# Second token group's input-norm row sums moved from the Vector to the Scalar engine, with retimed norm, projection and top-k steps in the main loop

A Trainium2 kernel in raw Bass, reviewed for correctness before it was run.

## The reference

~~~python
import math
import jax, jax.numpy as jnp
from jax import lax
import numpy as np
D_MODEL = 1024
BATCH = 1
SEQ = 512
DEPTH = 1
SB_HEADS = 8
SB_HEAD_DIM = 64
SB_WIDTH = SB_HEADS * SB_HEAD_DIM
SB_BLOCK = 128
GDN_HEADS = 4
GDN_HEAD_DIM = 128
GDN_WIDTH = GDN_HEADS * GDN_HEAD_DIM
GDN_CONV = 4
GDN_CHUNK = 64
D_MIX = SB_WIDTH + GDN_WIDTH
D_IN = 3 * SB_WIDTH + 4 * GDN_WIDTH + 2 * GDN_HEADS
PEER_HEADS = 8
PEER_NKEYS = 128
PEER_EXPERTS = PEER_NKEYS * PEER_NKEYS
PEER_DKEY = 256
PEER_HALF = PEER_DKEY // 2
PEER_TOPK = 16
PEER_TOKEN_BLOCK = 128
EPS = 1e-6
kernel_name = 'hybrid_stickbreak_gdn_peer'
def rms_norm(x, g):
    xf = x.astype(jnp.float32)
    y = xf * lax.rsqrt(jnp.mean(xf * xf, axis=-1, keepdims=True) + EPS)
    return (y * g.astype(jnp.float32)).astype(x.dtype)
def l2_normalize(x):
    return x * lax.rsqrt(jnp.sum(x * x, axis=-1, keepdims=True) + EPS)
def stick_breaking_attention(q, k, v):
    dtype = v.dtype
    q, k, v = (t.astype(jnp.float32) for t in (q, k, v))
    seq, head_dim = q.shape[2], q.shape[3]
    scale = head_dim ** -0.5
    outs = []
    for blk in range(seq // SB_BLOCK):
        start, end = blk * SB_BLOCK, (blk + 1) * SB_BLOCK
        z = jnp.einsum('bhqd,bhkd->bhqk', q[:, :, start:end], k[:, :, :end]) * scale
        causal = jnp.arange(end)[None, :] < (start + jnp.arange(SB_BLOCK))[:, None]
        log_keep = jnp.where(causal, jax.nn.log_sigmoid(-z), 0.0)
        rest = lax.cumsum(log_keep, axis=3, reverse=True) - log_keep
        weights = jnp.where(causal, jnp.exp(jax.nn.log_sigmoid(z) + rest), 0.0)
        outs.append(jnp.einsum('bhqk,bhkd->bhqd', weights, v[:, :, :end]))
    return jnp.concatenate(outs, axis=2).astype(dtype)
def causal_depthwise_conv(x, w):
    width, seq = w.shape[0], x.shape[1]
    xp = jnp.pad(x, ((0, 0), (width - 1, 0), (0, 0)))
    return sum(w[i] * xp[:, i:i + seq] for i in range(width))
def gated_delta_rule_chunked(q, k, v, g, beta):
    bsz, heads, seq, dk = q.shape
    dv = v.shape[-1]
    c = GDN_CHUNK
    n = seq // c
    q, k, v = (t.reshape(bsz, heads, n, c, -1) for t in (q, k, v))
    g = g.reshape(bsz, heads, n, c)
    beta = beta.reshape(bsz, heads, n, c)
    gc = lax.cumsum(g, axis=3)
    lower_incl = jnp.tril(jnp.ones((c, c), dtype=bool))
    lower_strict = jnp.tril(jnp.ones((c, c), dtype=bool), -1)
    diff = gc[..., :, None] - gc[..., None, :]
    decay_in = jnp.exp(jnp.where(lower_incl, diff, -jnp.inf))
    k_beta = k * beta[..., None]
    a_mat = jnp.where(lower_strict, jnp.einsum('bhnid,bhnjd->bhnij', k_beta, k) * decay_in, 0.0)
    eye = jnp.eye(c, dtype=q.dtype)
    t_inv = lax.linalg.triangular_solve(a_mat + eye, jnp.broadcast_to(eye, a_mat.shape),
                                        left_side=True, lower=True, unit_diagonal=True)
    u = jnp.einsum('bhnij,bhnjd->bhnid', t_inv, v * beta[..., None])
    w = jnp.einsum('bhnij,bhnjd->bhnid', t_inv, k_beta * jnp.exp(gc)[..., None])
    attn_intra = jnp.where(lower_incl, jnp.einsum('bhnid,bhnjd->bhnij', q, k) * decay_in, 0.0)
    q_dec = q * jnp.exp(gc)[..., None]
    k_dec = k * jnp.exp(gc[..., -1:] - gc)[..., None]
    chunk_decay = jnp.exp(gc[..., -1])
    def step(state, inp):
        q_c, k_c, u_c, w_c, a_c, d_c = inp
        v_new = u_c - jnp.einsum('bhcd,bhde->bhce', w_c, state)
        o_c = jnp.einsum('bhcd,bhde->bhce', q_c, state) + jnp.einsum('bhij,bhje->bhie', a_c, v_new)
        state = state * d_c[..., None, None] + jnp.einsum('bhcd,bhce->bhde', k_c, v_new)
        return state, o_c
    xs = tuple(jnp.moveaxis(t, 2, 0) for t in (q_dec, k_dec, u, w, attn_intra, chunk_decay))
    state0 = jnp.zeros((bsz, heads, dk, dv), dtype=q.dtype)
    _, o = lax.scan(step, state0, xs)
    return jnp.moveaxis(o, 0, 2).reshape(bsz, heads, seq, dv)
def gated_deltanet(qkv, z, a, b, conv_w, a_log, dt_bias, out_g):
    bsz, seq, _ = qkv.shape
    dtype = qkv.dtype
    f32 = jnp.float32
    qkv = jax.nn.silu(causal_depthwise_conv(qkv.astype(f32), conv_w.astype(f32)))
    qkv = qkv.reshape(bsz, seq, 3, GDN_HEADS, GDN_HEAD_DIM).transpose(2, 0, 3, 1, 4)
    q = l2_normalize(qkv[0]) * GDN_HEAD_DIM ** -0.5
    k = l2_normalize(qkv[1])
    v = qkv[2]
    beta = jax.nn.sigmoid(b.astype(f32)).transpose(0, 2, 1)
    g = (-jnp.exp(a_log.astype(f32)) * jax.nn.softplus(a.astype(f32) + dt_bias.astype(f32))).transpose(0, 2, 1)
    o = gated_delta_rule_chunked(q, k, v, g, beta)
    o = rms_norm(o.transpose(0, 2, 1, 3), out_g) * jax.nn.silu(
        z.astype(f32).reshape(bsz, seq, GDN_HEADS, GDN_HEAD_DIM))
    return o.reshape(bsz, seq, GDN_WIDTH).astype(dtype)
def peer_ffn(h, w_q, keys1, keys2, u_tab, v_tab):
    bsz, seq, d = h.shape
    tokens = bsz * seq
    hf = h.reshape(tokens, d)
    q = (hf @ w_q).astype(jnp.float32).reshape(tokens, PEER_HEADS, 2, PEER_HALF)
    s1 = jnp.einsum('thd,hnd->thn', q[:, :, 0], keys1.astype(jnp.float32))
    s2 = jnp.einsum('thd,hnd->thn', q[:, :, 1], keys2.astype(jnp.float32))
    v1, i1 = lax.top_k(s1, PEER_TOPK)
    v2, i2 = lax.top_k(s2, PEER_TOPK)
    cand_score = (v1[..., :, None] + v2[..., None, :]).reshape(tokens, PEER_HEADS, PEER_TOPK * PEER_TOPK)
    cand_id = (i1[..., :, None] * PEER_NKEYS + i2[..., None, :]).reshape(tokens, PEER_HEADS, PEER_TOPK * PEER_TOPK)
    top_score, pos = lax.top_k(cand_score, PEER_TOPK)
    expert_id = jnp.take_along_axis(cand_id, pos, axis=-1)
    gate = jax.nn.softmax(top_score, axis=-1)
    n_blocks = tokens // PEER_TOKEN_BLOCK
    sel = PEER_HEADS * PEER_TOPK
    xs = (hf.reshape(n_blocks, PEER_TOKEN_BLOCK, d),
          expert_id.reshape(n_blocks, PEER_TOKEN_BLOCK, sel),
          gate.reshape(n_blocks, PEER_TOKEN_BLOCK, sel))
    def block(args):
        xb, idb, gb = args
        u_sel = u_tab[idb].astype(jnp.float32)
        act = jax.nn.gelu(jnp.einsum('tkd,td->tk', u_sel, xb.astype(jnp.float32)), approximate=False)
        return jnp.einsum('tk,tkd->td', gb * act, v_tab[idb].astype(jnp.float32))
    y = lax.map(block, xs)
    return y.reshape(bsz, seq, d).astype(h.dtype)
def hybrid_layer(x, norm1_g, w_in, sb_q_norm_g, sb_k_norm_g, sb_out_norm_g, gdn_conv_w, gdn_a_log,
                 gdn_dt_bias, gdn_out_norm_g, w_out, norm2_g, peer_w_q, peer_keys1, peer_keys2,
                 peer_u, peer_v):
    bsz, seq, _ = x.shape
    h = rms_norm(x, norm1_g)
    proj = h @ w_in
    o1 = 3 * SB_WIDTH
    o2 = o1 + 3 * GDN_WIDTH
    o3 = o2 + GDN_WIDTH
    sb = proj[..., :o1].reshape(bsz, seq, 3, SB_HEADS, SB_HEAD_DIM)
    gdn_qkv = proj[..., o1:o2]
    gdn_z = proj[..., o2:o3]
    gdn_a = proj[..., o3:o3 + GDN_HEADS]
    gdn_b = proj[..., o3 + GDN_HEADS:]
    q = rms_norm(sb[:, :, 0], sb_q_norm_g).transpose(0, 2, 1, 3)
    k = rms_norm(sb[:, :, 1], sb_k_norm_g).transpose(0, 2, 1, 3)
    v = sb[:, :, 2].transpose(0, 2, 1, 3)
    sb_o = stick_breaking_attention(q, k, v).transpose(0, 2, 1, 3)
    sb_o = rms_norm(sb_o, sb_out_norm_g).reshape(bsz, seq, SB_WIDTH)
    gdn_o = gated_deltanet(gdn_qkv, gdn_z, gdn_a, gdn_b, gdn_conv_w, gdn_a_log, gdn_dt_bias, gdn_out_norm_g)
    x = x + jnp.concatenate([sb_o, gdn_o], axis=-1) @ w_out
    x = x + peer_ffn(rms_norm(x, norm2_g), peer_w_q, peer_keys1, peer_keys2, peer_u, peer_v)
    return x
def setup_inputs(seed: int = 0) -> dict:
    key = jax.random.key(seed)
    ks = jax.random.split(key, 17)
    f32 = jnp.float32
    L = DEPTH
    def nrm(k, shape, scale):
        return jax.random.normal(k, shape, f32) * scale
    def gain(k, shape):
        return 1.0 + 0.02 * jax.random.normal(k, shape, f32)
    dt = jnp.exp(jax.random.uniform(ks[8], (L, GDN_HEADS), f32, math.log(1e-3), math.log(1e-1)))
    return {
        'x': jax.random.normal(ks[0], (BATCH, SEQ, D_MODEL), f32),
        'norm1_g': gain(ks[1], (L, D_MODEL)),
        'w_in': nrm(ks[2], (L, D_MODEL, D_IN), D_MODEL ** -0.5),
        'sb_q_norm_g': gain(ks[3], (L, SB_HEAD_DIM)),
        'sb_k_norm_g': gain(ks[4], (L, SB_HEAD_DIM)),
        'sb_out_norm_g': gain(ks[5], (L, SB_HEAD_DIM)),
        'gdn_conv_w': nrm(ks[6], (L, GDN_CONV, 3 * GDN_WIDTH), GDN_CONV ** -0.5),
        'gdn_a_log': jnp.log(jax.random.uniform(ks[7], (L, GDN_HEADS), f32, 1.0, 16.0)),
        'gdn_dt_bias': dt + jnp.log(-jnp.expm1(-dt)),
        'gdn_out_norm_g': gain(ks[9], (L, GDN_HEAD_DIM)),
        'w_out': nrm(ks[10], (L, D_MIX, D_MODEL), D_MIX ** -0.5),
        'norm2_g': gain(ks[11], (L, D_MODEL)),
        'peer_w_q': nrm(ks[12], (L, D_MODEL, PEER_HEADS * PEER_DKEY), D_MODEL ** -0.5),
        'peer_keys1': nrm(ks[13], (L, PEER_HEADS, PEER_NKEYS, PEER_HALF), PEER_HALF ** -0.5),
        'peer_keys2': nrm(ks[14], (L, PEER_HEADS, PEER_NKEYS, PEER_HALF), PEER_HALF ** -0.5),
        'peer_u': nrm(ks[15], (L, PEER_EXPERTS, D_MODEL), D_MODEL ** -0.5),
        'peer_v': nrm(ks[16], (L, PEER_EXPERTS, D_MODEL), PEER_TOPK ** -0.5),
    }
def reference(x, norm1_g, w_in, sb_q_norm_g, sb_k_norm_g, sb_out_norm_g, gdn_conv_w, gdn_a_log,
              gdn_dt_bias, gdn_out_norm_g, w_out, norm2_g, peer_w_q, peer_keys1, peer_keys2,
              peer_u, peer_v):
    for layer in range(DEPTH):
        x = hybrid_layer(x, norm1_g[layer], w_in[layer], sb_q_norm_g[layer], sb_k_norm_g[layer],
                         sb_out_norm_g[layer], gdn_conv_w[layer], gdn_a_log[layer], gdn_dt_bias[layer],
                         gdn_out_norm_g[layer], w_out[layer], norm2_g[layer], peer_w_q[layer],
                         peer_keys1[layer], peer_keys2[layer], peer_u[layer], peer_v[layer])
    return x
_drawn_inputs = setup_inputs
def setup_inputs(seed=0):
    import zlib
    import numpy as np
    out = dict(_drawn_inputs(seed))
    spreads = {}
    factors = {'sb_q_norm_g': 5.552,
     'sb_k_norm_g': 6.448,
     'sb_out_norm_g': 3.399,
     'gdn_out_norm_g': 15.256,
     'norm2_g': 13.034}
    for name, (base, spread) in spreads.items():
        noise = np.random.default_rng([zlib.crc32(name.encode()), seed]).standard_normal(out[name].shape)
        drawn = base * np.exp(spread * noise) if base else spread * noise
        out[name] = __import__('jax').numpy.asarray(drawn.astype(out[name].dtype))
    for name, factor in factors.items():
        out[name] = (out[name] * factor).astype(out[name].dtype)
    return out
~~~

## The kernel before

This version passed the check below.

Parts that the change does not touch are left out, as marked.

~~~python
import math
from contextlib import ExitStack
import concourse.bass as bass
from concourse import mybir
ALU = mybir.AluOpType
ACT = mybir.ActivationFunctionType
AX = mybir.AxisListType
F32 = mybir.dt.float32
I32 = mybir.dt.int32
U32 = mybir.dt.uint32
P = 128
D = 1024
T = 512
NT = T // P
DC = D // P
SBH, SBD = 8, 64
SBW = SBH * SBD
GH, GD = 4, 128
GW = GH * GD
CONV = 4
EPS = 1e-6
COL_GQ, COL_Z = 3 * SBW, 3 * SBW + 3 * GW
COL_AB = COL_Z + GW
PH, NKEYS, HALF, TOPK = 8, 128, 128, 16
NS = 2 * PH
SEL = PH * TOPK
NEG = -1.0e30
LOWEST = -3.0e38
NL = 7
KB = 256
GT = 2
NG = NT // GT
TG = GT * P
BLOCK_COL = {"gq": COL_GQ, "gk": COL_GQ + GW, "gv": COL_GQ + 2 * GW, "z": COL_Z,
             "sq": 0, "sk": SBW, "sv": 2 * SBW}
CHANNELS = ("gq", "gk", "gv")
BLOCKS = [["gk", "gq", "gv", "z", "sk", "sq", "sv"], ["sk", "sq", "sv", "gk", "gq", "gv", "z"]]
WCOLS = 256
NBLK = 2 * len(BLOCKS[0])
NUNIT = 2 * NBLK
WRING = [3, 2]
AT_ONCE = [4, 2, 1, 1]
def step_heads(t, i):
    n = AT_ONCE[t]
    return [i % 2 + 2 * (hh + n * (i // 2)) for hh in range(n)]
UH = 2
UK = UH * TOPK
NQ = P // UK
LAG = UK + 4
UNITS = NT * PH // UH
ZG, ZW = 36, 32
CHOOSE_AT, CHOOSE_EVERY = SEL - 15, 14
CHOSEN = {(i - 1) * SEL + CHOOSE_AT + CHOOSE_EVERY * h: (i, h) for i in range(1, NT) for h in range(PH)}
CHOSEN.update({n: (0, h) for h, n in enumerate([0, 1] + [24 + CHOOSE_EVERY * h for h in range(PH - 2)])})
PARTS = 3
PART_AT = {n + part: (i, h, part) for n, (i, h) in CHOSEN.items() for part in range(PARTS)}
SOFT = {n + 2: (i * PH + h) // UH for n, (i, h) in CHOSEN.items() if h % UH == UH - 1}
def spread(main, extra):
    out, j = [], 0
    for i, m in enumerate(main):
        out.append(m)
        want = len(extra) * (i + 1) // len(main)
        out += extra[j:want]
        j = want
    return out
def unit(g, u):
    b, k = divmod(u, 2)
    return BLOCKS[g][b // 2], b % 2, k
def unit_of(g, name, part, k):
    return 4 * BLOCKS[g].index(name) + 2 * part + k
def inverse(t):
    return [("bc", t, 0), ("kk", t, 0)] + [(kind, t, lv) for lv in range(NL) for kind in ("x", "y")]
def recur(t):
    return [("nw", t, 0), ("vn", t, 0), ("os", t, 0), ("on", t, 0)]
def stick(tiles, ahead):
    steps = [(t, i) for t in tiles for i in range(SBH // AT_ONCE[t])]
    out = []
    for k in range(len(steps) + ahead + 1):
        for kind, behind in (("z", 0), ("r", ahead), ("o", ahead + 1), ("sp", 1)):
            if 0 <= k - behind < len(steps):
                out.append((kind,) + steps[k - behind])
    return out
STICKS = [step[1:] for tiles in ([0, 1], [2, 3]) for step in stick(tiles, 2) if step[0] == "z"]
def route(t):
    return [("h2T", t, 0), ("h2T", t, 1), ("q", t, 0), ("q", t, 1), ("s", t, 0), ("q", t, 2), ("s", t, 1),
            ("q", t, 3), ("s", t, 2), ("s", t, 3)]
def first_group():
    after = {0: [("ga", 0, 0)], 1: [("silu", 0, 0), ("ga", 0, 1)], 4: [("silu", 0, 3), ("sqr", 0, 0)],
             5: [("ss", 0, 0), ("silu", 0, 4), ("ga", 0, 2)], 8: [("silu", 0, 7), ("sqr", 0, 1)],
             9: [("ss", 0, 1), ("silu", 0, 8)],
             10: [("silu", 0, 9), ("qk", 0, 0), ("qk", 1, 0)], 13: [("mv", 0, 0)], 14: [("mv", 1, 0), ("mk", 0, 0)],
             15: [("mk", 1, 0)], 18: [("sn", 0, 1)], 19: [("sn", 1, 1)], 20: [("sback", 0, 1)],
             21: [("sback", 1, 1)], 22: [("sn", 0, 0)], 23: [("sn", 1, 0)], 24: [("sback", 0, 0)], 25: [("sback", 1, 0)]}
    head, late = [], []
    for u in range(NUNIT):
        at = head if u <= 5 else late
        at.append(("proj", 0, u))
        at += after[u] if u in after else [("silu", 0, u - 1)] if 1 <= u <= 12 else []
    chains = []
    for a, b in zip(inverse(0), inverse(1)):
        chains += [a, b]
    out = [("xsc", 0, 0)] + [("ht", 0, i) for i in range(DC)] + head + spread(late, chains)
    out += [("z", 0, 0), ("z", 0, 1), ("nw", 0, 0), ("sp", 0, 0), ("r", 0, 0), ("vn", 0, 0), ("sp", 0, 1), ("r", 0, 1), ("o", 0, 0), ("os", 0, 0),
            ("o", 0, 1), ("on", 0, 0), ("osn", 0, 0), ("z", 1, 0), ("z", 1, 1), ("nw", 1, 0), ("mix", 0, 1),
            ("sp", 1, 0), ("r", 1, 0), ("vn", 1, 0), ("mix", 0, 0), ("sp", 1, 1), ("r", 1, 1), ("o", 1, 0), ("wo", 0, 0), ("z", 1, 2), ("o", 1, 1),
            ("add", 0, 0), ("wo", 0, 1), ("sp", 1, 2), ("r", 1, 2), ("add", 0, 1), ("n2", 0, 0), ("z", 1, 3), ("os", 1, 0), ("o", 1, 2),
            ("sp", 1, 3), ("r", 1, 3)]
    out += route(0)[:2] + [("o", 1, 3), ("on", 1, 0), ("osn", 1, 0), ("q", 0, 0), ("mix", 1, 1), ("mix", 1, 0), ("s", 0, 0),
                           ("wo", 1, 0), ("choose", 0, 0), ("wo", 1, 1), ("add", 1, 0), ("add", 1, 1), ("n2", 1, 0),
                           ("q", 0, 1), ("s", 0, 1), ("q", 0, 2), ("s", 0, 2), ("q", 0, 3), ("s", 0, 3)]
    return out + route(1)
def second_group():
    out = [("ht", 1, i) for i in range(DC)]
    norms = {3: ("sn", 2, 1), 5: ("sback", 2, 1), 6: ("sback", 3, 1), 7: ("sn", 2, 0), 9: ("sback", 2, 0), 10: ("sback", 3, 0)}
    for u in range(12):
        out.append(("proj", 1, u))
        if u in norms:
            out.append(norms[u])
    out += stick([2, 3], 2) + [("osn", 2, 0), ("ga", 1, 0)]
    for u in range(12, NUNIT):
        out.append(("proj", 1, u))
        if 13 <= u <= 24:
            out.append(("silu", 1, u - 1))
        out += {13: [("ga", 1, 1)], 16: [("sqr", 1, 0)], 17: [("ss", 1, 0)], 18: [("ga", 1, 2)], 20: [("sqr", 1, 1)],
                21: [("ss", 1, 1)]}.get(u, [])
    cost = {"ht": 0.4, "proj": 1.5, "silu": 0.0, "sp": 0.5, "r": 0.5, "ga": 0.5, "sqr": 0.0, "ss": 0.7, "x": 0.8, "y": 0.8, "add": 0.8, "sn": 0.9, "sback": 0.6, "o": 0.5, "bc": 1.2,
            "kk": 0.8, "qk": 0.8, "mk": 0.6, "mv": 0.6, "nw": 0.8, "os": 1.2, "on": 1.2, "mix": 0.6, "wo": 2.0}
    return [(step, cost.get(step[0], 1.0)) for step in out]
SCALE_AT, BEGIN = 18, 20
DELTA = 140
LEVELS = DELTA + 8
RECUR = LEVELS + 4 * NL
MIXED = RECUR + 20
END = MIXED + 14
def delta_places():
    a, b = GT, GT + 1
    out = [(DELTA, ("bc", a, 0)), (DELTA + 1, ("bc", b, 0)), (DELTA + 2, ("kk", a, 0)), (DELTA + 3, ("kk", b, 0)),
           (DELTA + 4, ("qk", a, 0)), (DELTA + 5, ("qk", b, 0)), (DELTA + 6, ("mv", a, 0)), (DELTA + 7, ("mk", a, 0))]
    for lv in range(NL):
        out += [(LEVELS + 4 * lv + 2 * k, (kind, t, lv)) for k, kind in enumerate("xy") for t in (a, b)]
    n = RECUR
    out += [(n, ("nw", a, 0)), (n + 2, ("vn", a, 0)), (n + 4, ("os", a, 0)), (n + 5, ("mv", b, 0)), (n + 5, ("mk", b, 0)),
            (n + 6, ("on", a, 0)), (n + 8, ("nw", b, 0)), (n + 9, ("mix", a, 0)), (n + 10, ("vn", b, 0)), (n + 11, ("mix", a, 1)),
            (n + 12, ("os", b, 0)), (n + 14, ("on", b, 0))]
    n = MIXED
    return out + [(n, ("wo", a, 0)), (n + 2, ("add", a, 0)), (n + 4, ("wo", a, 1)), (n + 6, ("add", a, 1)), (n + 6, ("mix", b, 0)),
                  (n + 7, ("mix", b, 1)), (n + 8, ("wo", b, 0)), (n + 10, ("add", b, 0)), (n + 12, ("wo", b, 1)), (n + 14, ("add", b, 1))]
def places():
    at = {}
    steps = second_group()
    at.setdefault(SCALE_AT, []).append(("xsc", 1, 0))
    total, done = sum(c for _, c in steps), 0.0
    for step, c in steps:
        at.setdefault(BEGIN + int(done / total * (DELTA - BEGIN)), []).append(step)
        done += c
    for n, step in delta_places():
        at.setdefault(n, []).append(step)
    at.setdefault(END + 1, []).append(("n2", 2, 0))
    for j, step in enumerate(route(2)):
        at.setdefault(END + 9 + 3 * j, []).append(step)
    at.setdefault(2 * SEL + 64, []).append(("n2", 3, 0))
    for j, step in enumerate(route(3)):
# ... lines 163 to 186 left out
def layer_kernel(nc, x, norm1_g, w_in, w_ab, sb_q_norm_g, sb_k_norm_g, sb_out_norm_g, gdn_conv_w, gdn_a_log,
# ... lines 188 to 193 left out
    BEFORE, AT = first_group(), places()
    ORDER = BEFORE + [step for n in sorted(AT) for step in AT[n]]
# ... lines 196 to 202 left out
    BEFORE_USES = {b: max(n for step, (bb, n) in USE.items() if bb == b) for b in (4, 5, 6, 7)}
    UNITS_DONE = [step for step in ORDER if step[0] == "proj" and unit(step[1], step[2])[0] in CHANNELS]
    NORMED = [step for step in ORDER if step[0] == "sn"]
    with ExitStack() as ctx:
        def sb(name, shape, dt=F32):
            return ctx.enter_context(nc.sbuf_tensor(name, shape, dt))
        def sem(name):
            return ctx.enter_context(nc.semaphore(name))
# ... lines 211 to 221 left out
        S = at(189, GH, P)
# ... lines 223 to 265 left out
        UB, VB = 8, 8
        TAIL = NT * SEL - UK
# ... lines 268 to 302 left out
        psum = ctx.enter_context(nc.psum_tensor("psum", [P, 8, 512], F32))
# ... lines 304 to 355 left out
        def _(sp):
            def w_block(g, b):
                block_ = BLOCK_COL[BLOCKS[g][b // 2]] // WCOLS + b % 2
                slot = b % WRING[g]
                if b >= WRING[g]:
                    sp.wait_ge(*filled("proj", g, 2 * (b - WRING[g]) + 1))
                sp.dma_start(wbuf[g][slot], w_in[block_]).then_inc(w_block_in[g][slot], 16)
            for t in range(GT):
                sp.dma_start(xs[:, t], x_d[:, t]).then_inc(x_in[t], 16)
            w_block(0, 0)
            sp.dma_start(g1c[:], norm1_g).then_inc(s["g1_in"], 16)
# ... lines 367 to 377 left out
            for c in range(5):
                sp.dma_start(w_out_s[0][c], w_out_d[:, c]).then_inc(s["wout_in"], 16)
            sp.wait_ge(*filled("proj", 0, NUNIT - 1))
            sp.wait_ge(*filled("sback", 1, 0))
            for c in range(DC):
                sp.dma_start(w_q_s[0][c], w_q_d[:, c]).then_inc(s["wq_in"], 16)
# ... lines 384 to 389 left out
            for t in range(GT, NT):
                sp.dma_start(xs[:, t], x_d[:, t]).then_inc(x_in[t], 16)
            sp.wait_ge(*filled("q", 1, 3))
            for b in range(NBLK):
                w_block(1, b)
            sp.wait_ge(*filled("ss", 1, 1))
            sp.dma_start(w_out_s[1][2], w_out_d[:, 2]).then_inc(s["wout_in"], 16)
            for t in range(GT, NT):
# ... lines 398 to 410 left out
            for c in (0, 1, 2, 6):
                sp.dma_start(w_q_s[1][c], w_q_d[:, c]).then_inc(s["wq_in"], 16)
            sp.wait_ge(*filled("mix", 3, 1))
            sp.dma_start(keysT, keys_t[0].rearrange("a d n -> d a n")).then_inc(s["keys_in"], 16)
            sp.wait_ge(*filled("wo", 3, 1))
            for c in (3, 4, 5, 7):
                sp.dma_start(w_q_s[1][c], w_q_d[:, c]).then_inc(s["wq_in"], 16)
            for i in range(NT):
                sp.wait_ge(s["y_out"], i + 1)
                for q in range(NQ):
                    sp.dma_start(out_d[q * UK:(q + 1) * UK, i], xs[q::NQ, i]).then_inc(s["stored"], 16)
            sp.wait_ge(s["stored"], 16 * NQ * NT)
        @block.gpsimd
# ... lines 424 to 494 left out
        def _(pe):
# ... lines 496 to 515 left out
            def gate_steps(g, i):
# ... lines 517 to 526 left out
                elif i == 2:
# ... lines 528 to 533 left out
                    pe.matmul(ps[:, n:2 * n], tri_gt[:], gall, start=True, stop=True)
                    pe.matmul(ps[:, 2 * n:3 * n], ones[:], gall, start=True, stop=True).then_inc(filled("ga", g, 2)[0], 1)
            def attention(kind, t, i):
                n, w = STICKS.index((t, i)), AT_ONCE[t] * P
                width = (t + 1) * w
                g = t // GT
                if kind == "z":
                    ps = claim("z", t, i)
                    if i == 0:
                        pe.wait_ge(s["consts"], 1)
                        for tt in range(g * GT, t + 1):
                            pe.wait_ge(*read("sback", tt, 1))
                        pe.wait_ge(*read("sback", t, 0))
                    pe.matmul(ps[:, t * w:width], ident[:], sb_mask.unsqueeze(1).to_broadcast([P, AT_ONCE[t], P]),
                              start=True, stop=False, skip_group_check=True)
# ... lines 549 to 565 left out
                else:
                    ps = claim("o", t, i)
                    if i == 0:
                        for u in range(unit_of(g, "sv", 0, 0), unit_of(g, "sv", 1, 1) + 1):
                            pe.wait_ge(*read("proj", g, u))
                    pe.wait_ge(*read("z", t, i))
                    for hh, h in enumerate(step_heads(t, i)):
# ... lines 573 to 576 left out
            def delta(kind, t, i):
# ... lines 578 to 581 left out
                if kind == "bc":
                    pe.wait_ge(s["gate_dve"], 3 * g + 3)
                    a, b = claim("bc", t), claim("bc", t, 0, 1)
                    for h in range(GH):
                        mm = pe.matmul(a[:, cols[h]], g_[:, t, h:h + 1].to_broadcast([P, P]), tri_le[:], start=True, stop=True)
                    mm.then_inc(filled("bc", t)[0], 1)
                    for h in range(GH):
                        mm = pe.matmul(b[:, cols[h]], brs[:, t, h:h + 1].to_broadcast([P, P]), ident[:], start=True, stop=True)
                    mm.then_inc(filled("bc", t, 0, 1)[0], 1)
                elif kind == "kk":
                    a = claim("kk", t)
                    pe.wait_ge(*read("bc", t, 0, 1))
                    for h in range(GH):
                        mm = pe.matmul(a[:, cols[h]], gkT[g][:, h, tile_], kbT[t][:, h], start=True, stop=True)
# ... lines 596 to 665 left out
            def step_(kind, t, i):
                if kind == "ht":
                    ps = claim("ht", t, i)
                    pe.wait_ge(s["diag_rdy"], t + 1)
                    for k in range(GT):
                        mm = pe.matmul(ps[:, k * P:(k + 1) * P], xs[:, GT * t + k, i * P:(i + 1) * P], diag[t][:, k], start=True, stop=True)
                    mm.then_inc(filled("ht", t, i)[0], 1)
                elif kind == "proj":
                    project(t, i)
                elif kind == "ga":
                    gate_steps(t, i)
                elif kind == "ss":
                    ps = claim("ss", t, i)
                    pe.wait_ge(s["gsq_rdy"], 2 * t + i + 1)
                    for k in range(GT):
                        for h in range(GH):
                            mm = pe.matmul(ps[:, k * GH + h:k * GH + h + 1], gsq[t][:, h, k * P:(k + 1) * P], ones[:, 0:1],
                                           start=True, stop=True)
                    mm.then_inc(filled("ss", t, i)[0], 1)
                elif kind == "sback":
                    ps = claim("sback", t, i)
                    pe.wait_ge(s["snorm"], NORMED.index(("sn", min(t, GT), i)) + 1)
                    for c in range(SBH // 2):
                        mm = pe.transpose(ps[:, c * P:(c + 1) * P], stage["sk" if i else "sq"][t // GT][:, t % GT, c * P:(c + 1) * P],
                                          ident[:])
                    mm.then_inc(filled("sback", t, i)[0], 1)
                elif kind in ("z", "r", "o"):
                    attention(kind, t, i)
                elif kind == "mix":
# ... lines 695 to 699 left out
                    for c in range(4):
                        src = (og if i else osb)[t // GT][:, t % GT, c * P:(c + 1) * P]
                        mm = pe.transpose(ps[:, c * P:(c + 1) * P], src, ident[:])
                    mm.then_inc(filled("mix", t, i)[0], 1)
                elif kind == "wo":
                    ps = claim("wo", t, i)
                    for a in range(2):
                        pe.wait_ge(*read("mix", t, a))
                    if i == 0:
                        pe.wait_ge(s["wout_in"], 16 * DC * (t // GT + 1))
# ... lines 710 to 779 left out
        def _(act):
            def gate_steps(g, i):
# ... lines 782 to 792 left out
                elif i == 2:
                    act.wait_ge(*filled("ga", g, 2))
                    act.preload_act_table_set("natural_log_exp_and_others")
                    sums = bank_for("ga", g, 2)[:, 0:3 * GT * GH].rearrange("p (a t h) -> p a t h", a=3, t=GT)
                    act.mul(ngc[:, tiles], sums[:, 0], -1.0)
                    act.activation(egc[:, tiles], sums[:, 0], ACT.Exp)
                    act.activation(ekd[:, tiles], sums[:, 1], ACT.Exp)
                    act.activation(etot[:, tiles], sums[:, 2], ACT.Exp).then_inc(read("ga", g, 2)[0], 1)
                    act.wait_ge(s["rs_rdy"], 2 * g + 1)
                    act.activation(lnrs[:, tiles], rs_k[:, tiles], ACT.Ln).then_inc(s["gate_act"], 1)
            def projected(g, u):
                name, part, k = unit(g, u)
                ps = bank_for("proj", g, u)[:, 0:TG]
                act.wait_ge(*filled("proj", g, u))
                if name in CHANNELS:
                    n = UNITS_DONE.index(("proj", g, u))
# ... lines 809 to 813 left out
                else:
                    dst = sv[g] if name == "sv" else stage[name][g]
                    ins = act.copy(dst[:, k, part * WCOLS:(part + 1) * WCOLS], ps)
                ins.then_inc(read("proj", g, u)[0], 1)
            def silu(g, u):
                name, part, k = unit(g, u)
                n = UNITS_DONE.index(("proj", g, u))
                act.wait_ge(s["conv_done"], n + 1)
                dst = {"gk": gkT, "gq": gqT, "gv": gvT}[name][g][:, 2 * part + k]
                act.activation(dst, conv[g][n % 2], ACT.Silu).then_inc(s["silu_done"], 1)
            def attention(kind, t, i):
                n, g = STICKS.index((t, i)), t // GT
                width = (t + 1) * AT_ONCE[t] * P
                if kind == "z":
                    e = ez[g][n % 2][:, 0:width]
                    if n == 0:
                        act.preload_act_table_set("natural_log_exp_and_others")
                    act.wait_ge(*filled("z", t, i))
                    if n >= 2:
                        act.wait_ge(s["sp_rdy"], n - 1)
                    act.activation(e, bank_for("z", t, i)[:, 0:width], ACT.Abs)
                    act.drain()
                    act.activation(e, e, ACT.Exp, scale=-1.0)
                    act.drain()
                    act.activation(e, e, ACT.Ln, bias=1.0).then_inc(s["l_rdy"], 1)
                elif kind == "r":
                    act.wait_ge(s["r_ps"], n + 1)
                    if n >= 2:
                        act.wait_ge(*filled("o", *STICKS[n - 2]))
                    act.activation(wts[g][n % 2][:, 0:width], bank_for("z", t, i)[:, 0:width], ACT.Exp).then_inc(read("z", t, i)[0], 1)
                else:
                    hs, n = step_heads(t, i), AT_ONCE[t]
                    act.wait_ge(*filled("o", t, i))
                    act.copy(osb[g][:, t % GT].rearrange("p (h d) -> p h d", d=SBD)[:, hs[0]:hs[-1] + 1:2],
                             bank_for("o", t, i)[:, 0:n * SBD].rearrange("p (h d) -> p h d", d=SBD)).then_inc(read("o", t, i)[0], 1)
            def step_(kind, t, i):
                g = t // GT
                if kind == "xsc" and t == 0:
                    act.wait_ge(x_in[1], 16)
                    act.activation(junk[0][1], xs[:, 1], ACT.Square, accum_out=xss[:, 1:2]).then_inc(s["xss_rdy"], 1)
                elif kind == "ht":
                    if t == 0 and i == 0:
                        act.wait_ge(s["g1_in"], 16)
                    act.wait_ge(*filled("ht", t, i))
                    act.activation(hT[t][:, i], bank_for("ht", t, i)[:, 0:TG], ACT.Copy, scale=g1c[:, i:i + 1]).then_inc(read("ht", t, i)[0], 1)
                elif kind == "proj":
                    projected(t, i)
                elif kind == "silu":
                    silu(t, i)
                elif kind == "ga":
                    gate_steps(t, i)
                elif kind == "sqr":
                    act.drain()
                    if i:
                        act.wait_ge(*filled("ss", t, 0))
                    act.activation(gsq[t], (gqT if i else gkT)[t], ACT.Square).then_inc(s["gsq_rdy"], 1)
                elif kind == "sn":
                    n = NORMED.index(("sn", t, i))
                    if n:
                        act.wait_ge(s["snorm"], n)
                    act.drain()
                    rows_of = stage["sk" if i else "sq"][g]
                    if g:
                        act.activation(squares[g], rows_of, ACT.Square).then_inc(s["sq_rdy"], 1)
                    else:
                        act.activation(squares[g][:, t], rows_of[:, t], ACT.Square).then_inc(s["sq_rdy"], 1)
                elif kind == "sback":
                    act.wait_ge(*filled("sback", t, i))
                    act.activation((skT if i else sqT)[g][:, :, t % GT * P:(t % GT + 1) * P], heads(bank_for("sback", t, i)), ACT.Copy,
                                   scale=sgc[:, i:i + 1]).then_inc(read("sback", t, i)[0], 1)
                elif kind in ("z", "r", "o"):
                    attention(kind, t, i)
                elif kind == "bc":
                    act.wait_ge(*filled("bc", t))
                    if t == 3:
                        for i in range(SBH // AT_ONCE[3]):
                            act.wait_ge(*filled("o", 3, i))
                    act.activation(qdT[t], heads(bank_for("bc", t)), ACT.Exp).then_inc(s["qd_rdy"], 1)
                    act.wait_ge(*read("bc", t))
                    for h in range(GH):
                        ins = act.activation(decT[t][:, h], decT[t][:, h], ACT.Exp, bias=ngc[:, t, h:h + 1])
                    ins.then_inc(s["dec_rdy"], 1)
                elif kind == "mk":
                    act.wait_ge(s["gate_dve"], 3 * g + 3)
                    act.wait_ge(*filled("mk", t))
                    ps = heads(bank_for("mk", t))
                    for h in range(GH):
                        act.activation(kd[t][:, h], ps[:, h], ACT.Copy, scale=ekd[:, t, h:h + 1])
                        ins = act.activation(kbe[t][:, h], ps[:, h], ACT.Copy, scale=nbe[:, t, h:h + 1])
                    ins.then_inc(read("mk", t)[0], 1)
                elif kind == "mv":
                    act.wait_ge(s["gate_dve"], 3 * g + 2)
                    act.wait_ge(*filled("mv", t))
                    for h in range(GH):
                        ins = act.activation(vb[t][:, h], heads(bank_for("mv", t))[:, h], ACT.Copy, scale=beta[:, t, h:h + 1])
                    ins.then_inc(read("mv", t)[0], 1)
                elif kind in ("nw", "vn"):
                    act.wait_ge(*filled(kind, t))
# ... lines 912 to 918 left out
                elif kind == "osn":
                    act.drain()
                    act.activation(osb_sq[t], osb[g] if t >= GT else osb[g][:, t], ACT.Square).then_inc(s["osq_rdy"], 1)
                elif kind == "mix":
                    act.wait_ge(*filled("mix", t, i))
                    if t == 3 and i == 0:
                        act.wait_ge(*filled("wo", 2, 1))
                    gain = ggc[:] if i else sgc[:, 2:3]
                    act.activation(mixT[t][:, 4 * i:4 * i + 4], heads(bank_for("mix", t, i)), ACT.Copy, scale=gain
                                   ).then_inc(read("mix", t, i)[0], 1)
                elif kind == "h2T":
                    act.wait_ge(*filled("h2T", t, i))
# ... lines 931 to 933 left out
                elif kind == "q":
                    act.wait_ge(*filled("q", t, i))
                    if t >= 2:
                        act.wait_ge(s["picked"], (t - 1) * PH)
                    act.copy(qs[t % 2][:, 4 * i:4 * i + 4], heads(bank_for("q", t, i))).then_inc(read("q", t, i)[0], 1)
                elif kind == "s":
# ... lines 940 to 947 left out
            def finish(i):
                act.wait_ge(s["v_free"], SEL * (i + 1))
                for half in range(2):
                    ins = act.copy(xs[:, i, half * 512:(half + 1) * 512], bank[6 + half])
                ins.then_inc(s["y_out"], 1)
            def load_h2(i):
                act.wait_ge(s["h2_rdy"], i + 1)
# ... lines 955 to 959 left out
                for half in range(2):
                    ins = act.copy(bank[4 + half], h2[:, half * 512:(half + 1) * 512])
                ins.then_inc(s["h2p_rdy"], 1)
            def gelu(k):
                c = slice(k % (SEL // UK) * UK, (k % (SEL // UK) + 1) * UK)
# ... lines 965 to 969 left out
                i, c = divmod(n, SEL)
                if i and c == 0 and i < NT:
                    load_h2(i)
                if n and n % UK == 0:
                    gelu(n // UK - 1)
                    act.preload_act_table_set("natural_log_exp_and_others")
                if i and c == LAG:
                    finish(i - 1)
                if n in SOFT:
                    soft(SOFT[n])
                for step in AT.get(n, []):
                    step_(*step)
            finish(NT - 1)
        @block.vector
        def _(dve):
            def rsqrt(dst, v, n, add):
                t = st[:, 2, 0:dst.shape[-1]]
                w = st[:, 1, 0:dst.shape[-1]]
                dve.tensor_scalar(w, v, n, add, ALU.mult, ALU.add)
                dve.drain()
                dve.tensor_scalar(dst.bitcast(I32), w.bitcast(I32), 1, None, ALU.arith_shift_right)
                dve.drain()
                dve.tensor_scalar(dst.bitcast(I32), dst.bitcast(I32), -1.0, float(0x5F3759DF), ALU.mult, ALU.add)
                dve.drain()
                for _ in range(3):
                    dve.tensor_tensor(t, dst, dst, ALU.mult)
                    dve.drain()
                    dve.scalar_tensor_tensor(t, t, -0.5, w, ALU.mult, ALU.mult)
                    dve.drain()
                    dve.scalar_tensor_tensor(dst, t, 1.5, dst, ALU.add, ALU.mult)
                    dve.drain()
            def scale_x(g):
                n = GT * g
                for k in range(GT if g else 1):
                    dve.wait_ge(x_in[n + k], 16)
                    dve.tensor_tensor_reduce(junk[g][k], xs[:, n + k], xs[:, n + k], 1.0, 0.0, ALU.mult, ALU.add,
                                             xss[:, n + k:n + k + 1])
                if g == 0:
                    dve.wait_ge(s["xss_rdy"], 1)
                dve.drain()
                rsqrt(xsc[:, n:n + GT], xss[:, n:n + GT], 1.0 / D, EPS)
                if g == 0:
                    dve.wait_ge(s["ident_rdy"], 1)
                else:
                    for i in range(2):
                        dve.wait_ge(*filled("mix", 1, i))
                for k in range(GT):
                    ins = dve.tensor_scalar(diag[g][:, k], ident[:], xsc[:, n + k:n + k + 1], None, ALU.mult)
                ins.then_inc(s["diag_rdy"], 1)
            def conv_unit(g, u):
                name, part, k = unit(g, u)
                n = UNITS_DONE.index(("proj", g, u))
                ch = CHANNELS.index(name) * GH + 2 * part + k
                if n == 0:
                    dve.wait_ge(s["consts"], 1)
                    dve.wait_ge(s["par_in"], 16 * len(pars))
                r, c, w = raw[g][n % 2], conv[g][n % 2], cwc[:, ch]
                dve.wait_ge(*read("proj", g, u))
                dve.tensor_copy(r[:, 0:CONV - 1], halo[:, ch])
                if n >= 2:
                    dve.wait_ge(s["silu_done"], n - 1)
                dve.drain()
                dve.tensor_scalar(c, r[:, 0:TG], w[:, 0:1], None, ALU.mult)
                if g == 0:
                    dve.tensor_copy(halo[:, ch], r[:, TG:TG + CONV - 1])
                for j in range(1, CONV):
                    dve.drain()
                    ins = dve.scalar_tensor_tensor(c, r[:, j:j + TG], w[:, j:j + 1], c, ALU.mult, ALU.add)
                ins.then_inc(s["conv_done"], 1)
            def gate_steps(g, i):
                tiles = of(g)
                if i == 0:
                    dve.wait_ge(*filled("ga", g, 0))
                    dve.wait_ge(s["par_in"], 16 * len(pars))
                    ps = bank_for("ga", g, 0)[:, 0:GT * 2 * GH].rearrange("p (t c) -> p t c", t=GT)
                    dve.tensor_copy(ab[:, tiles], ps).then_inc(read("ga", g, 0)[0], 1)
                    dve.drain()
                    dve.tensor_tensor(gt1[:, tiles], ab[:, tiles, 0:GH], abc[:, GH:].unsqueeze(1).to_broadcast([P, GT, GH]), ALU.add)
# ... lines 1048 to 1071 left out
            def lengths(g, i):
                n = GT * GH
                dve.wait_ge(*filled("ss", g, i))
                dve.drain()
                dve.tensor_copy(st[:, 3, 0:n], bank_for("ss", g, i)[:, 0:n]).then_inc(read("ss", g, i)[0], 1)
                dve.drain()
                dst = (rq if i else rs_k)[:, of(g)].rearrange("p t h -> p (t h)")
# ... lines 1079 to 1100 left out
            def attention(t, i):
# ... lines 1102 to 1105 left out
                if n >= 2:
                    dve.wait_ge(s["r_ps"], n - 1)
                dve.scalar_tensor_tensor(sp_[g][n % 2][:, 0:width], z, 0.0, e, ALU.max, ALU.add).then_inc(s["sp_rdy"], 1)
            def delta(kind, t, i):
                g = t // GT
                tile_ = slice(t % GT * P, (t % GT + 1) * P)
                every = ident[:].unsqueeze(1).to_broadcast([P, GH, P])
                if kind == "bc":
                    dve.wait_ge(s["qd_rdy"], t + 1)
                    dve.drain()
                    dve.tensor_tensor(decT[t], heads(bank_for("bc", t)), causal_add[:].unsqueeze(1).to_broadcast([P, GH, P]), ALU.add
                                      ).then_inc(read("bc", t)[0], 1)
                    dve.wait_ge(s["silu_done"], 12 * g + 4)
                    dve.wait_ge(*filled("bc", t, 0, 1))
                    dve.tensor_tensor(kbT[t], gkT[g][:, :, tile_], heads(bank_for("bc", t, 0, 1)), ALU.mult
                                      ).then_inc(read("bc", t, 0, 1)[0], 1)
                elif kind == "kk":
                    dve.wait_ge(*filled("kk", t))
# ... lines 1124 to 1161 left out
                elif kind == "os":
# ... lines 1163 to 1165 left out
                    dve.drain()
                    dve.tensor_tensor(S, S, heads(bank_for("os", t, 0, 1)), ALU.add).then_inc(read("os", t, 0, 1)[0], 1)
                    dve.drain()
                    dve.engine_nop().then_inc(s["s_rdy"], 1)
                elif kind == "on":
# ... lines 1171 to 1173 left out
                    for u in range(unit_of(g, "z", 0, 0), unit_of(g, "z", 1, 1) + 1):
                        dve.wait_ge(*read("proj", g, u))
                    dve.drain()
                    dve.tensor_reduce(ss, heads(og_sq[t]), AX.X, ALU.add)
# ... lines 1178 to 1183 left out
                    for h in range(GH):
                        c = slice(h * GD, (h + 1) * GD)
                        ins = dve.scalar_tensor_tensor(og[g][:, t % GT, c], og[g][:, t % GT, c], rs[:, h:h + 1], ztok[g][:, t % GT, c],
                                                       ALU.mult, ALU.mult)
                    ins.then_inc(s["on_rdy"], 1)
            def norm2(t):
                xt = xs[:, t]
# ... lines 1191 to 1200 left out
            def step_(kind, t, i):
# ... lines 1202 to 1210 left out
                elif kind == "sn":
                    dve.wait_ge(s["sq_rdy"], NORMED.index(("sn", t, i)) + 1)
                    v, sq = stage["sk" if i else "sq"][g], squares[g]
                    if g == 0:
# ... lines 1215 to 1221 left out
                elif kind == "add":
                    dve.wait_ge(*filled("wo", t, i))
                    xv = xs[:, t, i * 512:(i + 1) * 512]
                    dve.tensor_tensor(xv, xv, bank_for("wo", t, i), ALU.add).then_inc(read("wo", t, i)[0], 1)
                elif kind == "n2":
                    norm2(t)
# ... lines 1228 to 1254 left out
            def choose_best(t, h):
# ... lines 1256 to 1264 left out
                if h % UH == UH - 1:
                    ins.then_inc(s["best_rdy"], 1)
            def choose_rows(t, h):
                c = slice(h * TOPK, (h + 1) * TOPK)
# ... lines 1269 to 1281 left out
                dve.drain()
                dve.scalar_tensor_tensor(into_id[:, c], id1, float(NKEYS), id2, ALU.mult, ALU.add).then_inc(s["eid_rdy"], 1)
                if h % UH == UH - 1:
                    k = (t * PH + h) // UH
                    if k >= 2 * PH // UH:
                        dve.wait_ge(s["v_free"], (k - 2 * PH // UH + 1) * UK)
                    dve.drain()
                    dve.transpose(eidT[k % (2 * PH // UH)], into_id[:, (h - UH + 1) * TOPK:(h + 1) * TOPK]).then_inc(s["eidT_rdy"], 1)
            def choose(t, h, part):
                if part == 0:
# ... lines 1292 to 1340 left out
_OUTS = ((1, T, D), "float32")
def kernel(**inputs):
# ... lines 1343 to 1356 left out
    for name in ("x", "norm1_g", "w_in", "w_ab", "sb_q_norm_g", "sb_k_norm_g", "sb_out_norm_g", "gdn_conv_w", "gdn_a_log",
# ... lines 1358 to 1360 left out
        args.append(nc.dram_tensor(f"in_{name}", v.shape, _mybir.dt.from_np(v.dtype), kind="ExternalInput").ap())
    out = nc.dram_tensor("out_0", _OUTS[0], _mybir.dt.from_np(_np.dtype(_OUTS[1])), kind="ExternalOutput").ap()
# ... lines 1363 to 1366 left out
~~~

## The change

The change takes load off the Vector engine in the main loop. The sums of squares for the second pair of token tiles are now computed by ScalarE `Square` activations with `accum_out`. They are handed to `scale_x` through `xss_rdy`, which now counts one increment per group. The second group's scaling and projections start later, its query and key norms come later among the projections, and head 2 of the first tile is chosen earlier so that its gathers can start sooner.

~~~diff
--- before.py
+++ after.py
@@ -50,9 +50,9 @@
 UNITS = NT * PH // UH
 ZG, ZW = 36, 32
 CHOOSE_AT, CHOOSE_EVERY = SEL - 15, 14
 CHOSEN = {(i - 1) * SEL + CHOOSE_AT + CHOOSE_EVERY * h: (i, h) for i in range(1, NT) for h in range(PH)}
-CHOSEN.update({n: (0, h) for h, n in enumerate([0, 1] + [24 + CHOOSE_EVERY * h for h in range(PH - 2)])})
+CHOSEN.update({n: (0, h) for h, n in enumerate([0, 1, 20] + [24 + CHOOSE_EVERY * h for h in range(1, PH - 2)])})
 PARTS = 3
 PART_AT = {n + part: (i, h, part) for n, (i, h) in CHOSEN.items() for part in range(PARTS)}
 SOFT = {n + 2: (i * PH + h) // UH for n, (i, h) in CHOSEN.items() if h % UH == UH - 1}
 def spread(main, extra):
@@ -110,24 +110,24 @@
                            ("q", 0, 1), ("s", 0, 1), ("q", 0, 2), ("s", 0, 2), ("q", 0, 3), ("s", 0, 3)]
     return out + route(1)
 def second_group():
     out = [("ht", 1, i) for i in range(DC)]
-    norms = {3: ("sn", 2, 1), 5: ("sback", 2, 1), 6: ("sback", 3, 1), 7: ("sn", 2, 0), 9: ("sback", 2, 0), 10: ("sback", 3, 0)}
+    norms = {5: [("sn", 2, 1)], 7: [("sback", 2, 1)], 8: [("sback", 3, 1)], 9: [("sn", 2, 0)],
+             11: [("sback", 2, 0), ("sback", 3, 0)]}
     for u in range(12):
         out.append(("proj", 1, u))
-        if u in norms:
-            out.append(norms[u])
+        out += norms.get(u, [])
     out += stick([2, 3], 2) + [("osn", 2, 0), ("ga", 1, 0)]
     for u in range(12, NUNIT):
         out.append(("proj", 1, u))
         if 13 <= u <= 24:
             out.append(("silu", 1, u - 1))
         out += {13: [("ga", 1, 1)], 16: [("sqr", 1, 0)], 17: [("ss", 1, 0)], 18: [("ga", 1, 2)], 20: [("sqr", 1, 1)],
                 21: [("ss", 1, 1)]}.get(u, [])
-    cost = {"ht": 0.4, "proj": 1.5, "silu": 0.0, "sp": 0.5, "r": 0.5, "ga": 0.5, "sqr": 0.0, "ss": 0.7, "x": 0.8, "y": 0.8, "add": 0.8, "sn": 0.9, "sback": 0.6, "o": 0.5, "bc": 1.2,
+    cost = {"ht": 0.4, "proj": 1.7, "silu": 0.0, "sp": 0.5, "r": 0.5, "ga": 0.5, "sqr": 0.0, "ss": 0.7, "x": 0.8, "y": 0.8, "add": 0.8, "sn": 0.9, "sback": 0.6, "o": 0.5, "bc": 1.2,
             "kk": 0.8, "qk": 0.8, "mk": 0.6, "mv": 0.6, "nw": 0.8, "os": 1.2, "on": 1.2, "mix": 0.6, "wo": 2.0}
     return [(step, cost.get(step[0], 1.0)) for step in out]
-SCALE_AT, BEGIN = 18, 20
+SCALE_AT, BEGIN = 26, 34
 DELTA = 140
 LEVELS = DELTA + 8
 RECUR = LEVELS + 4 * NL
 MIXED = RECUR + 20
@@ -847,11 +847,17 @@
                     act.copy(osb[g][:, t % GT].rearrange("p (h d) -> p h d", d=SBD)[:, hs[0]:hs[-1] + 1:2],
                              bank_for("o", t, i)[:, 0:n * SBD].rearrange("p (h d) -> p h d", d=SBD)).then_inc(read("o", t, i)[0], 1)
             def step_(kind, t, i):
                 g = t // GT
-                if kind == "xsc" and t == 0:
-                    act.wait_ge(x_in[1], 16)
-                    act.activation(junk[0][1], xs[:, 1], ACT.Square, accum_out=xss[:, 1:2]).then_inc(s["xss_rdy"], 1)
+                if kind == "xsc":
+                    if g:
+                        for i in range(2):
+                            act.wait_ge(*filled("mix", 1, i))
+                    for k in range(0 if g else 1, GT):
+                        n = GT * g + k
+                        act.wait_ge(x_in[n], 16)
+                        ins = act.activation(junk[g][k], xs[:, n], ACT.Square, accum_out=xss[:, n:n + 1])
+                    ins.then_inc(s["xss_rdy"], 1)
                 elif kind == "ht":
                     if t == 0 and i == 0:
                         act.wait_ge(s["g1_in"], 16)
                     act.wait_ge(*filled("ht", t, i))
@@ -999,14 +1005,12 @@
                     dve.scalar_tensor_tensor(dst, t, 1.5, dst, ALU.add, ALU.mult)
                     dve.drain()
             def scale_x(g):
                 n = GT * g
-                for k in range(GT if g else 1):
-                    dve.wait_ge(x_in[n + k], 16)
-                    dve.tensor_tensor_reduce(junk[g][k], xs[:, n + k], xs[:, n + k], 1.0, 0.0, ALU.mult, ALU.add,
-                                             xss[:, n + k:n + k + 1])
                 if g == 0:
-                    dve.wait_ge(s["xss_rdy"], 1)
+                    dve.wait_ge(x_in[0], 16)
+                    dve.tensor_tensor_reduce(junk[0][0], xs[:, 0], xs[:, 0], 1.0, 0.0, ALU.mult, ALU.add, xss[:, 0:1])
+                dve.wait_ge(s["xss_rdy"], g + 1)
                 dve.drain()
                 rsqrt(xsc[:, n:n + GT], xss[:, n:n + GT], 1.0 / D, EPS)
                 if g == 0:
                     dve.wait_ge(s["ident_rdy"], 1)
~~~

## The check

The check is the build for the chip, then a run in the instruction-level simulator with its race detector on. The run must end, and the outputs must be finite and agree with the reference within bounds. The ways it can end:

A. it passes
B. a data race: two accesses to the same memory (SBUF, PSUM or DRAM) that nothing orders, a PSUM bank conflict among them
C. a semaphore race: a wait that different increments can meet, or an increment or clear that is not ordered with a wait and can change what the wait sees
D. deadlock or hang: instructions wait on each other for ever, whether the build finds the cycle, the simulator stops, or the run times out
E. NaN or inf turns up in an output or on the way
F. wrong values: finite, but they differ from the reference by more than the check allows
G. a read of memory that was never written or still holds another tile's data, or an access out of bounds
H. the build refuses the kernel: no space, an operand or instruction that the hardware rules do not allow, or a check of the builder such as low-precision accumulation
I. the chip stops the program with an error

## The review, before the run

**Least trusted: the new `xsc` branch of the Scalar `step_`.**

The branch tests `g`, and `step_` opens with `g = t // GT`, with `GT = 2`. For `xsc`, however, `t` is already a group number. The steps are `("xsc", 0, 0)` and `at.setdefault(SCALE_AT, []).append(("xsc", 1, 0))`, in the same style as `("ht", 1, i)`, which indexes `hT[t]` directly. The second step therefore has `t = 1` and `g = 1 // 2 = 0`.

At n = 26 ScalarE then does the following:
- `if g:` is false, so the `mix` waits are skipped.
- `range(0 if g else 1, GT)` is `range(1, 2)`, so k = 1 and n = 1.
- It waits on `x_in[1]`, which was met long ago. It squares `xs[:, 1]` again into `junk[0][1]`, writes `xss[:, 1:2]` and raises `xss_rdy` to 2.

On the Vector side, `scale_x(1)` must run with g = 1, since the earlier version needed it. Its `dve.wait_ge(s["xss_rdy"], g + 1)` asks for 2, so it is satisfied and nothing hangs. Three things follow.

1. `junk[0][1]` is written in the main loop. That scratch belongs to the first group's start. A separate `junk[1]` suggests its bytes serve something else by now, such as gather buffers, weights or scores. ScalarE gets here soon after `soft(0)` at n = 3, because its first `gelu` comes only at n = 32. Gathers and `w_block(1, b)` loads can be in flight, and no new wait orders this write against them.

2. `xss[:, 2:4]` has no visible writer. The deleted `tensor_tensor_reduce` loop was its producer. `rsqrt(xsc[:, 2:4], xss[:, 2:4], ...)` would read NaN fill, which spreads to `diag[1]`, `hT[1]` and tiles 2 and 3.

3. No visible line waits on `x_in[2]` or `x_in[3]` any more. The Vector waits were deleted, and the Scalar waits that should replace them resolve to `x_in[1]`. PE `ht` for group 1 reads `xs[:, 2]` and `xs[:, 3]` behind `diag_rdy >= 2` only. That chain now reaches back to `x_in[1]`, not to the SP loads of those tiles. This is an unordered DMA write against a PE read, whatever the timing.

Which appears first depends on the hidden memory map and on whether NaN stops the run mid-way. The scratch overwrite comes earliest in time, the unwritten `xss` next, and the `xs` race after it.

**Checked and found safe**
- Group 0: k = 1 and n = 1, the same instruction and the same first increment as before. `scale_x(0)` waits for 1.
- `xs[:, 1]` read at n = 26: ScalarE has already waited on `h2T` for tile 1, which follows `norm2(1)`, so the in-place adds are ordered before it.
- Rewriting `xss[:, 1:2]`: its reader `scale_x(0)` finished long before.
- `CHOSEN`: still eight heads for tile 0, at 0, 1, 20, 38, 52, 66, 80, 94. Parts 20 to 22 collide with nothing, and `SOFT` is unchanged because only the even head 2 moved. Per-head increments keep their order.
- `norms`: units 0-3 are `sk`, 4-7 `sq`, 8-11 `sv`. `sn(2,1)` after unit 5 and `sn(2,0)` after unit 9 have their inputs. Each `sback` follows its `sn`, and all precede the first `z` of tile 2. `NORMED` order is unchanged.
- PSUM banks: uses derive from `ORDER`, and each `claim` follows the previous reader, so the reordering carries through.
- `places`: with `BEGIN = 34` the last spread step lands at or below 139, before `DELTA = 140`. `xsc` at 26 precedes every `ht`.
- Activation table: `Square` already runs under the same set in `osn`.
- Deadlock: the only new cross-engine wait is Vector on `xss_rdy`, and ScalarE reaches n = 26 without Vector work beyond `soft(0)`.

**Chances:** A 2%, B 46%, C 1%, D 2%, E 22%, F 5%, G 20%, H 1%, I 1%.

Forecast: B.

## The result

The version read memory that it had not written, or went out of bounds.

~~~text
RuntimeError: Attempt to read data for sbuf tensor arena (id: 6) accessed memory that's uninitialized
~~~

## The repair

A later version passed the same check. Against the failing version:

~~~diff
--- before.py
+++ after.py
@@ -843,25 +843,25 @@
                     act.activation(wts[g][n % 2][:, 0:width], bank_for("z", t, i)[:, 0:width], ACT.Exp).then_inc(read("z", t, i)[0], 1)
                 else:
                     hs, n = step_heads(t, i), AT_ONCE[t]
                     act.wait_ge(*filled("o", t, i))
                     act.copy(osb[g][:, t % GT].rearrange("p (h d) -> p h d", d=SBD)[:, hs[0]:hs[-1] + 1:2],
                              bank_for("o", t, i)[:, 0:n * SBD].rearrange("p (h d) -> p h d", d=SBD)).then_inc(read("o", t, i)[0], 1)
             def step_(kind, t, i):
                 g = t // GT
                 if kind == "xsc":
-                    if g:
+                    if t:
                         for i in range(2):
                             act.wait_ge(*filled("mix", 1, i))
-                    for k in range(0 if g else 1, GT):
-                        n = GT * g + k
+                    for k in range(0 if t else 1, GT):
+                        n = GT * t + k
                         act.wait_ge(x_in[n], 16)
-                        ins = act.activation(junk[g][k], xs[:, n], ACT.Square, accum_out=xss[:, n:n + 1])
+                        ins = act.activation(junk[t][k], xs[:, n], ACT.Square, accum_out=xss[:, n:n + 1])
                     ins.then_inc(s["xss_rdy"], 1)
                 elif kind == "ht":
                     if t == 0 and i == 0:
                         act.wait_ge(s["g1_in"], 16)
                     act.wait_ge(*filled("ht", t, i))
                     act.activation(hT[t][:, i], bank_for("ht", t, i)[:, 0:TG], ACT.Copy, scale=g1c[:, i:i + 1]).then_inc(read("ht", t, i)[0], 1)
                 elif kind == "proj":
                     projected(t, i)
                 elif kind == "silu":
~~~

## Why

**The fault.** The step `("xsc", 1, 0)`, placed by `at.setdefault(SCALE_AT, []).append(("xsc", 1, 0))`, carries a group number in its second field. The Scalar engine's `step_` treats that field as a tile number: `g = t // GT`. With `GT = 2` and `t = 1` this gives `g = 0`. The old branch, `if kind == "xsc" and t == 0:`, only handled group 0, where tile and group numbers agree. The new branch handles both groups but indexes with `g`.

**What ScalarE does on the second `xsc`, at n = 26.**
- `if g:` is false, so the two `mix` waits are skipped.
- `range(0 if g else 1, GT)` is `range(1, 2)`, so k = 1 only.
- `n = GT * g + k` is 1. The engine waits on `x_in[1]`, squares tile 1 again and writes `xss[:, 1:2]`.
- `ins.then_inc(s["xss_rdy"], 1)` raises the semaphore from 1 to 2.

**What the Vector engine then does.** The call that reaches `scale_x` lies in omitted lines. It must pass 1 for the second group, because the earlier version relied on that to scale tiles 2 and 3. So `n = GT * g` is 2. The wait `dve.wait_ge(s["xss_rdy"], g + 1)` needs 2 and is met. Next comes `rsqrt(xsc[:, n:n + GT], xss[:, n:n + GT], 1.0 / D, EPS)`, whose first instruction, `dve.tensor_scalar(w, v, n, add, ALU.mult, ALU.add)`, reads `xss[:, 2:4]`. The change deleted the `tensor_tensor_reduce` loop that used to write those columns, and nothing shown replaces it. That is a read of memory never written, which matches the message. The semaphore count was right, but it announced a different result.

**Why other harm was not reported first.** The `x_in[2]` and `x_in[3]` waits also disappeared. The PE's `ht` step reads `xs[:, 2]` and `xs[:, 3]` behind `pe.wait_ge(s["diag_rdy"], t + 1)`, and no other wait shown there covers those loads. The second `diag_rdy` increment follows the `rsqrt` in Vector order, so the `xss` read comes before that missing ordering can matter.

**The repair.** Two edits bear on the message.
- `range(0 if t else 1, GT)` gives k = 0 and 1.
- `n = GT * t + k` gives 2 and 3.
- Together they make the unchanged `accum_out=xss[:, n:n + 1]` write both missing columns before the increment.

The same `n` makes `act.wait_ge(x_in[n], 16)` wait for the two tile loads, so the lost DMA ordering returns through `xss_rdy` and `diag_rdy`.

`if t:` and `junk[t][k]` do not bear on the message. They give the second group its own scratch and make the `mix` waits ahead of it take effect. This is a cure: the producer now exists and is ordered before its reader. The retimed `CHOSEN`, `norms`, `cost`, `SCALE_AT` and `BEGIN` do not appear in the repair's diff, and the later version passed with them.

**Not settled.** The message names only `arena (id: 6)`, not the instruction. The allocation of `xss` is omitted, so its place in that arena is inferred. No run shows whether the stray write to `junk[0][1]` hit live data.

## On a chip

By the code, the fault would do harm on a chip too: tiles 2 and 3 would be scaled by factors computed from whatever bytes lie in `xss[:, 2:4]`, so their normalised inputs would in general be wrong. The PE could also read `xs[:, 2]` and `xs[:, 3]` before their loads land. The Trainium skill's page "DMA: Bandwidth & Descriptors" says that only the full completion count shows that all the data has landed, and no wait shown on that path is for those tiles' counts.

## The review in hindsight

The review found the cause exactly: `t = 1` and `g = 1 // 2 = 0`, the repeated square of tile 1, and `xss[:, 2:4]` without a writer. It then forecast B at 46% and gave G 20%.

The step that went wrong is the weight put on "The scratch overwrite comes earliest in time, the unwritten `xss` next". The stray write does come first, but counting it as a race assumed that `junk[0][1]` shared bytes with something live, which no printed line shows; that line of attack was speculation about a hidden memory map. The read of unwritten `xss` followed from printed lines and the one inference that `scale_x` is called with 1 for the second group.

The review also ranked its third point, the `xs` race, correctly as later than the `xss` read: `rsqrt` comes before the second `diag_rdy` increment in `scale_x`, and the PE waits on that increment. With that order, and a run that stops at the refused read, B among the review's points rested on the unsupported scratch overlap.

It also split the unwritten read between E and G, writing that the read "would read NaN fill, which spreads". The run shows that the simulator refused the read itself, so that weight belonged to G.

## What to carry to other kernels

When a branch that served only index 0 is widened to serve more, recheck the unit of each index: here a group number went through `t // GT`, which is harmless at 0 and wrong at 1. When work moves to another engine, evaluate the new producer's slices for every trip and match them with the slices the consumer reads. A semaphore count that adds up does not show that the right data was written. If several faults follow from one line, order them by what printed code proves before adding overlaps that depend on unseen addresses.
